# A change to a kernel

A Trainium2 kernel in raw Bass. Each change is traced through the code before it is run; then its result is given, and at the end why.

## The inputs

From the reference program:

~~~python
D_MODEL = 1024
BATCH = 1
SEQ = 256
DEPTH = 1
D_RNN = D_MODEL
N_RNN_BLOCKS = 8
RNN_BLOCK = D_RNN // N_RNN_BLOCKS
RNN_CONV_W = 4
LRU_C = 8.0
D_CONF = D_MODEL
CONF_CONV_W = 31
N_GROUPS = 4
EXPERTS_PER_GROUP = 8
N_EXPERTS = N_GROUPS * EXPERTS_PER_GROUP
TOP_K_IN_GROUP = 2
D_EXPERT = 256
RMS_EPS = 1e-6
LN_EPS = 1e-5
SPLITS = (D_RNN, 2 * D_RNN, 2 * D_RNN + D_CONF, 2 * D_RNN + 2 * D_CONF,
          2 * D_RNN + 2 * D_CONF + D_MODEL)
D_IN_PROJ = 2 * D_RNN + 2 * D_CONF + 2 * D_MODEL
kernel_name = "hawk_conformer_hmoe_block"
_drawn_inputs = setup_inputs
def setup_inputs(seed: int = 0) -> dict:
    key = jax.random.key(seed)
    ks = jax.random.split(key, 24)
    f32 = jnp.float32
    L = DEPTH
    def nrm(k, shape, scale):
        return jax.random.normal(k, shape, f32) * scale
    a0 = jax.random.uniform(ks[6], (L, D_RNN), f32, 0.9, 0.999)
    return {
        "x": jax.random.normal(ks[0], (BATCH, SEQ, D_MODEL), f32),
        "g_mix": 1.0 + nrm(ks[1], (L, D_MODEL), 0.01),
        "w_in": nrm(ks[2], (L, D_MODEL, D_IN_PROJ), D_MODEL ** -0.5),
        "rnn_conv_w": nrm(ks[3], (L, RNN_CONV_W, D_RNN), RNN_CONV_W ** -0.5),
        "rnn_conv_b": nrm(ks[4], (L, D_RNN), 0.01),
        "lru_w_r": nrm(ks[5], (L, N_RNN_BLOCKS, RNN_BLOCK, RNN_BLOCK), RNN_BLOCK ** -0.5),
        "lru_b_r": nrm(ks[7], (L, N_RNN_BLOCKS, RNN_BLOCK), 0.01),
        "lru_w_i": nrm(ks[8], (L, N_RNN_BLOCKS, RNN_BLOCK, RNN_BLOCK), RNN_BLOCK ** -0.5),
        "lru_b_i": nrm(ks[9], (L, N_RNN_BLOCKS, RNN_BLOCK), 0.01),
        "lru_a_param": jnp.log(a0) - jnp.log1p(-a0),
        "w_rnn_out": nrm(ks[10], (L, D_RNN, D_MODEL), D_RNN ** -0.5),
        "conf_conv_w": nrm(ks[11], (L, CONF_CONV_W, D_CONF), CONF_CONV_W ** -0.5),
        "conf_conv_b": nrm(ks[12], (L, D_CONF), 0.01),
        "conf_ln_g": 1.0 + nrm(ks[13], (L, D_CONF), 0.01),
        "conf_ln_b": nrm(ks[14], (L, D_CONF), 0.01),
        "w_conf_out": nrm(ks[15], (L, D_CONF, D_MODEL), D_CONF ** -0.5),
        "w_out": nrm(ks[16], (L, D_MODEL, D_MODEL), D_MODEL ** -0.5),
        "g_ffn": 1.0 + nrm(ks[17], (L, D_MODEL), 0.01),
        "w_group_router": nrm(ks[18], (L, D_MODEL, N_GROUPS), D_MODEL ** -0.5),
        "b_group_router": nrm(ks[19], (L, N_GROUPS), 0.01),
        "w_expert_router": nrm(ks[20], (L, D_MODEL, N_EXPERTS), D_MODEL ** -0.5),
        "b_expert_router": nrm(ks[21], (L, N_EXPERTS), 0.01),
        "w_gate": nrm(ks[22], (L, N_EXPERTS, D_MODEL, D_EXPERT), D_MODEL ** -0.5),
        "w_up": nrm(ks[23], (L, N_EXPERTS, D_MODEL, D_EXPERT), D_MODEL ** -0.5),
        "w_down": nrm(jax.random.fold_in(key, 99), (L, N_EXPERTS, D_EXPERT, D_MODEL), D_EXPERT ** -0.5),
        "g_final": 1.0 + nrm(jax.random.fold_in(key, 100), (D_MODEL,), 0.01),
    }
def setup_inputs(seed=0):
    import zlib
    import numpy as np
    out = dict(_drawn_inputs(seed))
    spreads = {}
    factors = {'g_mix': 12.03,
     'rnn_conv_b': 8.801,
     'lru_b_r': 36.98,
     'lru_b_i': 29.551,
     'conf_ln_g': 200.0,
     'conf_ln_b': 200.0,
     'b_group_router': 21.568,
     'b_expert_router': 64.0,
     'g_final': 181.31,
     'conf_conv_b': 8.0,
     'g_ffn': 8.0}
    for name, (base, spread) in spreads.items():
        noise = np.random.default_rng([zlib.crc32(name.encode()), seed]).standard_normal(out[name].shape)
        drawn = base * np.exp(spread * noise) if base else spread * noise
        out[name] = __import__('jax').numpy.asarray(drawn.astype(out[name].dtype))
    for name, factor in factors.items():
        out[name] = (out[name] * factor).astype(out[name].dtype)
    return out
~~~

## The kernel

This version passes the check below. Parts that the changes do not touch are left out, as marked.

~~~python
import itertools
from contextlib import ExitStack
import concourse.bass as bass
from concourse import mybir
F32 = mybir.dt.float32
F32R = mybir.dt.float32r
BF16 = mybir.dt.bfloat16
I32 = mybir.dt.int32
ALU = mybir.AluOpType
ACT = mybir.ActivationFunctionType
ENG = mybir.EngineType
AX = mybir.AxisListType.X
P = 128
T = 256
TC = T // P
D = 1024
KC = D // P
CONVW = 31
# ... lines 19 to 22 left out
NG = 4
NE = 32
PER_GROUP = NE // NG
FE = 256
FC = FE // P
SLOTS = 64
QUAD = 4
PANEL = 2048
# ... lines 31 to 52 stand in the diff
FIXED_UNITS = FIXED // QUAD * QUAD_UNITS
SPAN_UNITS = NE // QUAD // SPANS * QUAD_UNITS
def rows_quad(quad):
# ... lines 56 to 81 stand in the diff
R_GMIX, R_RCB, R_RCW, R_BR, R_BI, R_A, R_CCB, R_LNG, R_LNB, R_GFFN, R_CCW = 0, 1, 2, 6, 7, 8, 9, 10, 11, 12, 13
NROW = R_CCW + CONVW
def bcast(ap, axis, n):
    shape = list(ap.shape)
    shape[axis] = n
    return ap.broadcast_to(shape)
def build(nc, x, g_mix, w_in, rnn_conv_w, rnn_conv_b, lru_w_r, lru_b_r, lru_w_i, lru_b_i, lru_a_param,
          w_rnn_out, conf_conv_w, conf_conv_b, conf_ln_g, conf_ln_b, w_conf_out, w_out, g_ffn,
          w_group_router, b_group_router, w_expert_router, b_expert_router, w_gate, w_up, w_down,
          g_final, out):
    stack = ExitStack()
    mixer_mem = ExitStack()
    def sb(name, shape, dt=F32, where=None):
        return (where or stack).enter_context(nc.sbuf_tensor(name, shape, dt))
# ... lines 96 to 101 left out
    def sem(name):
        return stack.enter_context(nc.semaphore(name))
    with stack:
        ps = stack.enter_context(nc.psum_tensor("ps", [P, 8, 512], F32))
        with ExitStack() as alias:
            ring = sb("ring", [P, 2 * LOW, PANEL], F32, alias)
        ring_r = sb("ring_r", [P, 2 * LOW, PANEL], F32R)
        with ExitStack() as alias:
            hres = sb("hres", [P, TC, D], F32, alias)
            actT = sb("actT", [P, KC, T], F32, alias)
        extra = sb("extra", [P, 2, PANEL])
# ... lines 113 to 134 stand in the diff
        capacity = sb("capacity", [P, MAX_ROUNDS - 1])
        selT = sb("selT", [P, 2, T], F32R)
        wslot = sb("wslot", [P, 2])
        ssp = sb("ssp", [P, TC, SEG])
        u_hi = sb("u_hi", [P, KC, T], F32R, mixer_mem)
        u_lo = sb("u_lo", [P, KC, T], F32R, mixer_mem)
        MIXER = [("bufB", 0), ("bufG", 0), ("cpad", CONVW - 1), ("bufC", 0), ("bufD", 0), ("gateB", 0),
                 ("bufA", RNNW - 1), ("gateA", 0)]
        with ExitStack() as alias:
            bufB, bufG, cpad, bufC, bufD, gateB, bufA, gateA = (
                sb(name, [P, KC, T + pad], F32, alias) for name, pad in MIXER)
        _, bufG_r, cpad_r, bufC_r, _, _, bufA_r, gateA_r = (
            sb(name + "_r", [P, KC, T + pad], F32R, mixer_mem) for name, pad in MIXER)
        vecs = bufB[0:NROW, 0:4, :].rearrange("p a b -> p (a b)")
        gmix = bufD[0:KC, 0, 0:P]
        diag = bufG[:, 0, :]
# ... lines 151 to 173 stand in the diff
        sgate = sb("sgate", [P, FE], F32, moe_mem)
        with ExitStack() as alias:
# ... lines 176 to 182 stand in the diff
        router_in = sem("router_in")
        gffn_in = sem("gffn_in")
        gfin_in = sem("gfin_in")
        mixw_full = [sem(f"mixw_full{i}") for i in range(SEG)]
        ex_full = [sem(f"ex_full{i}") for i in range(RING)]
# ... lines 188 to 245 left out
        act_hT = sem("act_hT")
        dve_gw = sem("dve_gw")
        pe_logit = sem("pe_logit")
# ... lines 249 to 256 stand in the diff
        dve_mask = sem("dve_mask")
        dve_rank = sem("dve_rank")
        pe_rankT = sem("pe_rankT")
        dve_comb = sem("dve_comb")
# ... lines 261 to 268 left out
        pe_gather = sem("pe_gather")
        act_xslot = sem("act_xslot")
# ... lines 271 to 308 left out
        group_ps = ps[:, 7, T + TC * (NG + NE):T + TC * (NG + NE) + TC * NG].rearrange("p (t g) -> p t g", t=TC)
# ... lines 310 to 314 left out
            return ps[:, m % LRU_BANKS, 0:T]
        def gate_acc(i, j):
            return ps[:, 4 + i % 2, j * T:(j + 1) * T]
# ... lines 318 to 332 stand in the diff
        def pairs_done(b):
            return block_experts(b)[0] // 2 if b < BLOCKS else PAIRS
        def slot_kn(t, s):
            return t[:, s, :].rearrange("p (k n) -> p k n", k=KC)
        param_rows = [(R_GMIX, g_mix), (R_CCW, conf_conv_w[0]), (R_RCW, rnn_conv_w[0]), (R_RCB, rnn_conv_b),
                      (R_CCB, conf_conv_b), (R_GFFN, g_ffn),
                      (R_BR, lru_b_r.rearrange("l h j -> l (h j)")),
# ... lines 340 to 371 stand in the diff
                else:
                    sp.wait_ge(pe_down, pair + (2 if part == DOWN_ROWS else second + 1))
            def placed(at):
                return nc.values_load(order_e[0:1, bass.ds(at, 1)], engines=[ENG.SP], min_val=0, max_val=NE - 1)
            order = [(seg, p) for p in range(SEG) for seg in (SEG_CVAL, SEG_CGATE)]
            order += [(seg, p) for seg in (SEG_RNN, SEG_GELU, SEG_GA, SEG_GB, 6, 7, 8) for p in range(SEG)]
            for k in range(NMIX):
                if k >= SEG:
                    sp.wait_ge(pe_chunk, KC + 2 * (k - SEG + 1))
                seg, p = order[k]
                if seg < 6:
                    src = win_v[:, :, seg * D + p * PN: seg * D + (p + 1) * PN]
                else:
                    src = tail_v[seg - 6][:, :, p * PN:(p + 1) * PN]
# ... lines 386 to 390 left out
                else:
                    sp.dma_start(slot_kn(ring, MIX_SLOT + k % SEG), src).then_inc(mixw_full[k % SEG], 16)
                if k == HALVED - 1:
                    for r, v in param_parts:
                        sp.dma_start(vecs[r:r + v.shape[0], :], v).then_inc(vec_in, 16)
                if k == 5:
                    for w, v in enumerate((lru_w_r, lru_w_i)):
                        sp.dma_start(lruw[:, w, :, :], v[0].rearrange("h i j -> i h j")).then_inc(lruw_in, 16)
                if k == K_GB:
                    sp.dma_start(wrt[:, :, 0:NG], rows_by_chunk(w_group_router[0])).then_inc(router_in, 16)
# ... lines 401 to 424 stand in the diff
                experts = unit_places(n) if n < FIXED_UNITS else [placed(e) for e in unit_places(n)]
                place_free(0, n)
                load_unit(n, experts=experts)
            sp.wait_ge(rounds_ready, 1)
            n_rounds = nc.values_load(rounds[0:1, 0:1], engines=[ENG.SP], min_val=1, max_val=MAX_ROUNDS)
            with loop(ENG.SP, 1, n_rounds * SPANS) as i:
                for n in range(SPAN_UNITS):
                    experts = [placed(i % SPANS * (NE // SPANS) + e) for e in unit_places(n)]
                    place_free(i, n)
                    load_unit(n, experts=experts)
            sp.wait_ge(pe_gu, n_rounds * PAIRS)
            sp.dma_start(gfin, bcast(g_final.rearrange("(a d) -> a d", a=1), 0, P)).then_inc(gfin_in, 16)
            for tc in range(TC):
                for half in range(2):
                    cols = slice(half * D // 2, (half + 1) * D // 2)
                    if (tc, half) == LAST_OUT:
                        sp.wait_ge(gp_out, 1)
                    else:
                        sp.wait_ge(dve_out, 2 * tc + half + 1)
                    sp.dma_start(out_v[:, tc, cols], hres[:, tc, cols]).then_inc(out_done, 16)
            sp.wait_ge(out_done, 16 * 2 * TC)
        @block.gpsimd
        def _(gp):
            n = [0]
            def link(ins):
                n[0] += 1
                ins.then_inc(gp_step, 1)
                gp.wait_ge(gp_step, n[0])
            link(gp.memset(ident[:, :], 0.0))
            link(gp.memset(ones[:, :], 1.0))
            link(gp.affine_select(out=ident[:, :], in_=ident[:, :], compare_op=ALU.not_equal, fill=1.0, base=0,
                                  pattern=[[-1, P]], channel_multiplier=1))
            gp.memset(stat[:, 21:22], RMS_EPS).then_inc(gp_eps, 1)
            link(gp.memset(ones_b[:, :], 1.0))
            link(gp.affine_select(out=tri_b[:, :], in_=ones_b[:, :], compare_op=ALU.is_gt, fill=0.0, base=0,
                                  pattern=[[1, P]], channel_multiplier=-1))
            link(gp.memset(stat[:, 20:21], LN_EPS))
            link(gp.memset(bufA[:, :, 0:RNNW - 1], 0.0))
            link(gp.memset(cpad[:, :, 0:CONVW - 1], 0.0))
            link(gp.iota(iota_s[:, :], pattern=[[1, SLOTS]], base=1, channel_multiplier=0,
                         allow_small_or_imprecise_dtypes=True))
            link(gp.iota(desc[:, :], pattern=[[-1, NE]], base=NE, channel_multiplier=0,
                         allow_small_or_imprecise_dtypes=True))
            for kind, width in enumerate((SLOTS, SLOTS // 2)):
# ... lines 469 to 480 stand in the diff
                    link(gp.memset(place_slots[:, GROUP_PLACE[u]:GROUP_PLACE[u + 1]], float(SLOTS)))
            rank_first = 0
            for first, last in RANK_PLACES:
                link(gp.iota(place_d[:, first:last], pattern=[[-1, last - first]], base=NE - rank_first,
                             channel_multiplier=0, allow_small_or_imprecise_dtypes=True))
                rank_first += last - first
            link(gp.iota(capacity[:, :], pattern=[[SLOTS // 2, MAX_ROUNDS - 1]], base=SLOTS // 2, channel_multiplier=0,
                         allow_small_or_imprecise_dtypes=True))
            link(gp.iota(place_k[:, 0:1], pattern=[[0, 1]], base=0, channel_multiplier=1,
                         allow_small_or_imprecise_dtypes=True))
            link(gp.memset(place_k[:, 1:2], -1.0))
            link(gp.affine_select(out=place_k[:, 1:2], in_=place_k[:, 1:2], compare_op=ALU.is_ge, fill=0.0,
                                  base=-FIXED, pattern=[[0, 1]], channel_multiplier=1))
            link(gp.iota(place_k[:, 2:3], pattern=[[0, 1]], base=NE, channel_multiplier=-1,
                         allow_small_or_imprecise_dtypes=True))
            gp.affine_select(out=place_k[:, 2:3], in_=place_k[:, 2:3], compare_op=ALU.is_ge, fill=float(NE - FIXED),
                             base=FIXED, pattern=[[0, 1]], channel_multiplier=-1).then_inc(gp_place, 1)
            for k in POOL_LO:
                gp.wait_ge(act_whi, SPLIT.index(k) + 1)
                for part in range(WLO_PARTS):
                    cols = slice(part * PANEL // WLO_PARTS, (part + 1) * PANEL // WLO_PARTS)
# ... lines 502 to 513 stand in the diff
        @block.scalar
        def _(act):
            act.dma_start(gmix, g_mix.rearrange("a (c p) -> (a c) p", p=P)).then_inc(gmix_in, 16)
# ... lines 517 to 526 left out
            act.activation(stat[:, 4:6], stat[:, 0:2], ACT.Sqrt, scale=1.0 / D, bias=stat[:, 21:22]).then_inc(act_std, 1)
            act.wait_ge(dve_gmix, 1)
            for c in range(KC):
                act.wait_ge(pe_uT, c // 2 + 1)
                act.activation(actT[:, c, :], ps[:, 4 + c // 2, c % 2 * T:(c % 2 + 1) * T], ACT.Copy,
                               scale=lsc[:, 6, c:c + 1]).then_inc(act_xg, 1)
            for b in range(4):
                act.wait_ge(dve_uT, b + 1)
                act.activation(uT_pair(u_hi, b), uT_pair(u_full, b), ACT.Copy).then_inc(act_evac, 2)
# ... lines 536 to 544 left out
            def weight_hi(k):
                act.wait_ge(mixw_full[k % SEG], 16 * (k // SEG + 1))
                act.activation(ring_r[:, HI_SLOT + k % SEG, :], ring[:, MIX_SLOT + k % SEG, :], ACT.Copy
                               ).then_inc(act_whi, 1)
            def take_panel(k, func, dst, chunks=(0, 1)):
                for m in [2 * k + j for j in chunks]:
                    c = m % KC
                    act.wait_ge(pe_chunk, KC + m + 1)
                    act.activation(dst[:, c, 0:T], ps[:, m % 4, 0:T], func).then_inc(act_evac, 1)
# ... lines 554 to 666 left out
            act.activation(lnw[:, 2, :], ps[:, 5, 0:T], ACT.Sqrt, scale=1.0 / D, bias=stat[:, 20:21]).then_inc(act_sq, 1)
# ... lines 668 to 670 left out
            for h, half in enumerate(C_HALVES):
                for c in C_CHUNKS[h]:
                    act.activation(bufC[:, c, :], cpad[:, c, CONVW - 1:], ACT.Silu, scale=par[:, c, R_LNG:R_LNG + 1],
                                   bias=par[:, c, R_LNB:R_LNB + 1]).then_inc(act_silu, 1)
                act.wait_ge(act_silu, (h + 1) * KC // 2)
                act.activation(cpad_r[:, half, 0:T], bufC[:, half, :], ACT.Copy).then_inc(act_split, 1)
# ... lines 677 to 679 left out
            for p in range(SEG):
                weight_hi(K_YB + 2 + p)
                for c in (2 * p, 2 * p + 1):
                    act.wait_ge(dve_yb, 2 * c + 2)
                    act.activation(bufA_r[:, c, 0:T], gateA[:, c, :], ACT.Copy).then_inc(act_split, 1)
# ... lines 685 to 694 left out
            def take_hT(p):
                for c in (2 * p, 2 * p + 1):
                    act.wait_ge(pe_hT, c + 1)
                    act.activation(actT[:, c, :], ps[:, c % 2, 0:T], ACT.Copy).then_inc(act_hT, 1)
            ready(ACT.Sqrt, 1)
            for p in range(SEG):
# ... lines 701 to 705 left out
            take_hT(SEG - 1)
            act.wait_ge(dve_rstd2, 1)
            act.wait_ge(dve_hg, 2 * SEG)
# ... lines 709 to 719 stand in the diff
            act.activation(stat[:, 2:4], stat[:, 8:10], ACT.Exp).then_inc(act_rexp, 1)
            def weighted_hi(pair, downs, weights):
                act.wait_ge(pe_down, downs)
                act.wait_ge(dve_ws, weights)
                act.activation(y_hi[:, :], ps[:, 6:8, :].rearrange("p a b -> p (a b)"), ACT.Copy,
                               scale=wslot[:, pair:pair + 1]).then_inc(act_yhi, 1)
            count = count_register(ENG.Activation)
            with loop(ENG.Activation, 0, count) as r:
# ... lines 728 to 744 stand in the diff
                        if pair == 0:
                            weighted_hi(0, r * PAIRS + pairs_done(2 * u + 1), r * NE + 2 * pairs_done(2 * u + 1))
                act.wait_ge(dve_ws, (r + 1) * NE)
                for half in range(2):
                    act.wait_ge((pe_down_half, pe_down)[half], (r + 1) * PAIRS)
                    act.activation(y_hi[:, half * 512:(half + 1) * 512], ps[:, 6 + half, :], ACT.Copy,
                                   scale=wslot[:, 1:2]).then_inc(act_yhi, 1)
# ... lines 752 to 758 stand in the diff
            act.wait_ge(act_fssq, 1)
            act.activation(stat[:, 4:5], stat[:, 0:1], ACT.Sqrt, scale=1.0 / D, bias=stat[:, 21:22]).then_inc(act_fstd, 1)
            act.wait_ge(dve_fin, 1)
            act.activation(stat[:, 5:6], stat[:, 1:2], ACT.Sqrt, bias=stat[:, 21:22]).then_inc(act_fstd, 1)
            act.wait_ge(dve_fin, 3)
            act.activation(last_cols, ps[:, 3, :], ACT.Copy, scale=stat[:, 7:8]).then_inc(act_last, 1)
        @block.vector
        def _(v):
# ... lines 767 to 771 left out
            def link(ins):
                v.wait_ge(dve_step, step(ins))
            def weight_lo(k):
                v.wait_ge(act_whi, SPLIT.index(k) + 1)
                v.tensor_tensor(ring_r[:, MIX_SLOT + k % SEG, :], ring[:, MIX_SLOT + k % SEG, :],
                                ring_r[:, HI_SLOT + k % SEG, :].bitcast(F32), ALU.subtract).then_inc(dve_wlo, 1)
            def operand_lo(count, lo, full, hi):
                v.wait_ge(act_split, count - 1)
                v.tensor_tensor(lo, full, hi.bitcast(F32), ALU.subtract).then_inc(dve_split, 1)
# ... lines 781 to 801 left out
            for half, hi_sem, lo_sem in ((0, act_whi_early, dve_wlo_early), (1, act_whi, dve_wlo)):
                cols = slice(half * PANEL // 2, (half + 1) * PANEL // 2)
                v.wait_ge(hi_sem, 1)
                v.tensor_tensor(ring_r[:, MIX_SLOT + 1, cols], ring[:, MIX_SLOT + 1, cols],
                                ring_r[:, HI_SLOT + 1, cols].bitcast(F32), ALU.subtract).then_inc(lo_sem, 1)
            v.wait_ge(pe_par, 1)
            v.tensor_copy(par[:, :, :].rearrange("p k r -> p (k r)"), par_ps).then_inc(par_ready, 1)
# ... lines 809 to 881 left out
            def sum_chunks(src):
                v.tensor_reduce(lnw[:, 1, :], src.rearrange("p c t -> p t c"), AX, ALU.add).then_inc(dve_chunks, 1)
# ... lines 884 to 889 left out
            for h, half in enumerate(C_HALVES):
                cols = slice(h * D, (h + 1) * D)
# ... lines 892 to 908 left out
            v.tensor_tensor(centred, centred, bcast(lnw[:, 0:1, :], 1, KC), ALU.mult).then_inc(dve_norm, 1)
# ... lines 910 to 914 left out
            for p in range(SEG):
# ... lines 916 to 921 left out
                    operand_lo(6 + c, gateA_r[:, c, :], gateA[:, c, :], bufA_r[:, c, 0:T])
                weight_lo(K_YB + 2 + p)
            def ffn_gain(p):
# ... lines 925 to 931 stand in the diff
                for tc in range(TC):
                    v.wait_ge(pe_wout, 2 * p + tc + 1)
                    hcol = hres[:, tc, p * PN:(p + 1) * PN]
                    v.tensor_tensor(hcol, hcol, ps[:, 4 + tc, 0:PN], ALU.add).then_inc(dve_h, 1)
                if p == 1:
                    v.wait_ge(gffn_in, 16)
                    v.wait_ge(router_in, 64)
                    for c in range(KC):
                        v.tensor_scalar(wrt[:, c, :], wrt[:, c, :], par[:, c, R_GFFN:R_GFFN + 1], None, ALU.mult
# ... lines 941 to 944 left out
            v.wait_ge(act_ssq, TC + 2 * SEG)
            link(v.tensor_reduce(stat[:, 0:2], ssp[:, :, :], AX, ALU.add))
            v.tensor_scalar(stat[:, 2:4], stat[:, 0:2], 1.0 / D, RMS_EPS, ALU.mult, ALU.add).then_inc(dve_var, 1)
# ... lines 948 to 953 left out
            for tc in range(TC):
                last = step(v.scalar_tensor_tensor(out=logit_ps[:, tc, :], in0=ps[:, 2 + tc, 0:NG + NE],
                                                   scalar=stat[:, 6 + tc:7 + tc], in1=brt[:, :],
                                                   op0=ALU.mult, op1=ALU.add))
            v.wait_ge(dve_step, last)
# ... lines 959 to 966 left out
            is_top, q_e, first, rest, rank_in, q_2 = (route_ps[:, a, :, :] for a in (0, 1, 2, 3, 4, 1))
            kept, first_in, second = (rt[:, a, :, :] for a in (4, 11, 8))
# ... lines 969 to 975 left out
            v.tensor_tensor(rt[:, 0, :, 0:NG], gl, bcast(col(12), 2, NG), ALU.subtract).then_inc(dve_route, 1)
# ... lines 977 to 1015 left out
            for tc in range(TC):
                last = step(v.scalar_tensor_tensor(out=rank_in[:, tc, :], in0=ps[:, 6, NE * tc:NE * (tc + 1)],
# ... lines 1018 to 1021 left out
            def fill_sel(u, ranks):
                first, n = group_places(u)
# ... lines 1024 to 1160 left out
        def _(pe):
# ... lines 1162 to 1223 left out
            def split_panel(k, x_hi, x_lo, before, operand=None):
# ... lines 1225 to 1229 left out
                for m in (2 * k, 2 * k + 1):
                    before(m)
                    cols = slice((m % 2) * P, (m % 2 + 1) * P)
# ... lines 1233 to 1283 left out
            def h_transposes(p):
                for c in (2 * p, 2 * p + 1):
                    if c >= 2:
                        pe.wait_ge(act_hT, c - 1)
                    for tc in range(TC):
                        pe.wait_ge(dve_h, 2 * p + tc + 1)
                        last = pe.transpose(ps[:, c % 2, tc * P:(tc + 1) * P], hres[:, tc, c * P:(c + 1) * P],
                                            ident[:, :])
                    last.then_inc(pe_hT, 1)
            def logits(p):
                for c in (2 * p, 2 * p + 1):
                    pe.wait_ge(act_hT, c + 1)
                    for tc in range(TC):
                        last = pe.matmul(ps[:, 2 + tc, 0:NG + NE], actT[:, c, tc * P:(tc + 1) * P], wrt[:, c, :],
# ... lines 1298 to 1318 left out
            logits(SEG - 1).then_inc(pe_logit, 1)
            pe.wait_ge(gp_step, 16)
            pe.wait_ge(gp_place, 1)
            for b in range(4):
# ... lines 1323 to 1326 left out
                last = pe.matmul(ps[:, b, :], ident[:, :], hres[:, b // 2, b % 2 * 512:(b % 2 + 1) * 512],
                                 start=True, stop=False, skip_group_check=True)
            last.then_inc(pe_h_in, 1)
# ... lines 1330 to 1339 left out
            for tc in range(TC):
                last = pe.transpose(ps[0:NE, 7, tc * P:(tc + 1) * P], rt[:, 11, tc, :], ident[:, :])
            last.then_inc(pe_rankT, 1)
            keep_warm(1)
            def place_ranks():
# ... lines 1345 to 1347 left out
                for tc in range(TC):
                    pe.matmul(ranks_ps[:, tc * NE:(tc + 1) * NE], rankT0[:, tc * P:(tc + 1) * P],
                              place[:, 2, :], start=True, stop=True)
                pe.matmul(rankT_ps, place[:, 2, :], rankT0[:, :], start=True, stop=True).then_inc(pe_place, 1)
            def scatter(pair, y, halves=(0, 1), stop=False):
                for nn in halves:
                    for tc in range(TC):
                        last = pe.matmul(ps[:, 2 * tc + nn, :], selT[:, pair, tc * P:(tc + 1) * P],
# ... lines 1356 to 1379 stand in the diff
                    b = 2 * u + pair
                    first, count = block_experts(b)
                    width = P // count
                    if pair == 1:
                        pe.wait_ge(act_hidT, g * 2 + 1)
                    seconds = range(2) if count == QUAD else (pair,)
                    at_end = u == GROUPS - 1 and pair == 1
                    if at_end:
                        pe.wait_ge(dve_selT, g + 1)
# ... lines 1389 to 1410 stand in the diff
                                         start=(tc == 0), stop=(tc == TC - 1))
                    last.then_inc(pe_ws, 1)
                    if pair == 1:
                        pe.wait_ge(dve_selT, g + 1)
                    if b:
                        scatter(1 - pair, y_hi)
                    pe.wait_ge(dve_hid, g * 2 + (pair + 1))
                    for f in range(FC):
                        last = pe.transpose(ps[:, 4, f * P:(f + 1) * P], hid[:, f * P:(f + 1) * P], ident[:, :])
                    last.then_inc(pe_hidT, 1)
                    if b:
                        scatter(1 - pair, y_lo)
# ... lines 1423 to 1444 stand in the diff
                                                 start=(f == 0), stop=(f == FC - 1), skip_group_check=True)
                            if f == FC - 1:
                                last.then_inc((pe_down_half, pe_down)[nn], count // 2)
            count = count_register(ENG.PE)
            with loop(ENG.PE, 0, count) as i:
# ... lines 1450 to 1454 left out
                for half in range(2):
                    pe.wait_ge(act_yhi, i * ROUND_COPIES + (BLOCKS + half))
                    scatter(1, y_hi, halves=(half,))
                for half in range(2):
                    pe.wait_ge(dve_ylo, i * ROUND_COPIES + (BLOCKS + half))
# ... lines 1460 to 1464 left out
def kernel(**inputs):
# ... lines 1466 to 1470 left out
    for name in _INS:
        a = np.ascontiguousarray(inputs[name])
        arrays[f"in_{name}"] = a
        args.append(nc.dram_tensor(f"in_{name}", a.shape, mybir.dt.from_np(a.dtype), kind="ExternalInput").ap())
# ... lines 1475 to 1479 left out
~~~

## The check

Each version is built for the chip and then run in the instruction-level simulator with its race detector on. The run must end, and the outputs must be finite and agree with the reference within bounds. A version can fail by a data race, a semaphore race, a deadlock, NaN or inf, wrong values, a read of memory that it has not written, or a refusal by the build. The simulator fills memory that was never written with NaN and refuses most reads of bytes that still belong to an earlier tile.

## Change 1, to the kernel above

~~~diff
--- before.py
+++ after.py
@@ -31,22 +31,21 @@
 PN = PANEL // KC
 SEG = D // PN
 NMIX = 9 * SEG
-UNITS = 6
-RING = 10
+RING = 22
 PAIRS = NE // 2
-WIDE_GROUP = (False, True, False, True, False)
+WIDE_GROUP = (False, False, True, True, False)
 WIDE_EXPERTS = QUAD * sum(WIDE_GROUP)
 NEXT = 2 * QUAD
 GROUPS = len(WIDE_GROUP)
 BLOCKS = 2 * GROUPS
 GROUP_PLACE = [0, *itertools.accumulate(QUAD if wide else 2 * QUAD for wide in WIDE_GROUP)]
 FIXED = 8
-RANK_PLACES = [(0, 8), (8, 12), (20, 24), (12, 20), (24, 32)]
+RANK_PLACES = [(0, 8), (16, 24), (8, 16), (24, 32)]
 NARROW_FIXED = slice(0, FIXED)
 ROUND_COPIES = BLOCKS + 1
 LAST_OUT = (TC - 1, 1)
 MAX_ROUNDS = T // (SLOTS // 2)
-QUAD_UNITS = 6
+QUAD_UNITS = 12
 ROWS_QUAD = 3
 GATE, UP, DOWN_ROWS, DOWN = range(4)
 SPANS = 2
@@ -56,26 +55,28 @@
     return quad % (SPAN_UNITS // QUAD_UNITS) == ROWS_QUAD
 def quad_part(n):
     quad, m = divmod(n, QUAD_UNITS)
-    return quad, (GATE, UP, DOWN_ROWS if rows_quad(quad) else DOWN)[m // 2], m % 2
+    return quad, (GATE, UP, DOWN_ROWS if rows_quad(quad) else DOWN)[m // 4], m // 2 % 2, m % 2
 def unit_places(n):
-    quad, part, second = quad_part(n)
+    quad, part, second, j = quad_part(n)
     if part == DOWN_ROWS:
-        return [QUAD * quad + j for j in range(QUAD)]
-    return [QUAD * quad + 2 * second + j for j in range(2)]
+        return [QUAD * quad + 2 * j, QUAD * quad + 2 * j + 1]
+    return [QUAD * quad + 2 * second + j]
 def landed(n):
-    return sum(16 * (4 if quad_part(m)[1] == DOWN_ROWS else 2) for m in range(n % RING, n + 1, RING))
+    return sum(16 * len(unit_places(m)) for m in range(n % RING, n + 1, RING))
 def last_in(slot):
     return slot + (SPAN_UNITS - 1 - slot) // RING * RING
 def group_places(u):
     return GROUP_PLACE[u], GROUP_PLACE[u + 1] - GROUP_PLACE[u]
 SECOND = 512.0
 LOW = 6
+HIGH = 18
+GAIN_PLACE, OUT_PLACE = RING - 2, RING - 1
 K_RNN, K_GELU, K_GA, K_GB, K_YA, K_YB, K_WOUT = (n * SEG for n in range(2, 9))
 SPLIT = list(range(1, NMIX))
 POOL_LO = list(range(2, K_YB + 1)) + [K_WOUT + 2, K_WOUT + 3]
 DVE_LO = [k for k in SPLIT if k not in POOL_LO]
 HI_SLOT, MIX_SLOT = SEG, 2 * SEG
-GFIN_SLOT = 4
+GFIN_SLOT = 8
 HALVED = 2
 LRU_BANKS = 6
 WLO_PARTS = 2
@@ -113,22 +114,17 @@
         with ExitStack() as alias:
             hidT = sb("hidT", [P, FC, P], F32, alias)
             place = sb("place", [NE, 3, NE], F32, alias)
-        par = sb("par", [P, KC, NROW])
         ident = sb("ident", [P, P])
         ones = sb("ones", [P, P])
         tri_b = sb("tri_b", [P, P], BF16)
         ones_b = sb("ones_b", [P, P], BF16)
-        with ExitStack() as alias:
-            rankT0 = sb("rankT0", [NE, T], F32, alias)
-            order_e = sb("order_e", [1, NE], I32, alias)
-        wrt = sb("wrt", [P, KC, NG + NE])
-        brt = sb("brt", [P, NG + NE])
+        order_e = sb("order_e", [1, NE], I32)
         stat = sb("stat", [P, 22])
         rounds = sb("rounds", [P, 1], I32)
         iota_s = sb("iota_s", [P, SLOTS])
         desc = sb("desc", [P, NE])
         slot_no = sb("slot_no", [P, 2])
-        block_row = sb("block_row", [NE, BLOCKS, P], BF16)
+        ident_b = sb("ident_b", [NE, NE], BF16)
         place_k = sb("place_k", [NE, 3])
         place_d = sb("place_d", [NE, NE])
         place_slots = sb("place_slots", [P, NE + NEXT])
@@ -151,23 +147,26 @@
         lruw = gateB[:, :, :].rearrange("p (w a) (h j) -> p w (a h) j", w=2, h=2)
         lsc = sb("lsc", [P, 8, KC], F32, mixer_mem)
         lnw = sb("lnw", [P, 3, T], F32, mixer_mem)
+        par = sb("par", [P, KC, NROW], F32, mixer_mem)
+        wrt = sb("wrt", [P, KC, NG + NE], F32, mixer_mem)
+        brt = sb("brt", [P, NG + NE], F32, mixer_mem)
         mixer_mem.close()
         moe_mem = stack
-        ring_high = sb("ring_high", [P, 2 * (RING - 1 - LOW), PANEL], F32, moe_mem)
+        ring_high = sb("ring_high", [P, HIGH - 2 * LOW, PANEL], F32, moe_mem)
         rank = sb("rank", [P, TC, NE + NEXT], F32, moe_mem)
         comb_hl = sb("comb_hl", [P, TC, NE, 2], F32R, moe_mem)
         place_c = sb("place_c", [NE, 3], F32, moe_mem)
         with ExitStack() as alias:
             gffn = sb("gffn", [P, D], F32, alias)
-        hn_hi = sb("hn_hi", [P, TC, D], F32R, moe_mem)
-        with ExitStack() as alias:
-            hg = sb("hg", [P, TC, D], F32, alias)
-        hn_lo = sb("hn_lo", [P, TC, D], F32R, moe_mem)
-        xslot = sb("xslot", [P, KC, QUAD * SLOTS], F32, moe_mem)
+        ring_gain = sb("ring_gain", [P, PANEL], F32, moe_mem)
+        hn = sb("hn", [P, TC, D], F32, moe_mem)
+        ring_out = sb("ring_out", [P, PANEL], F32, moe_mem)
+        xslot = sb("xslot", [P, KC, P], F32, moe_mem)
         with ExitStack() as alias:
             rt = sb("rt", [P, 12, TC, NE], F32, alias)
             logit = sb("logit", [P, TC, NG + NE], F32, alias)
             mask = sb("mask", [P, TC, NE], BF16, alias)
+            rankT0 = sb("rankT0", [NE, T], F32, alias)
         y_hi = sb("y_hi", [P, D], F32R, moe_mem)
         y_lo = sb("y_lo", [P, D], F32R, moe_mem)
         sel = sb("sel", [P, TC, QUAD * SLOTS], F32R, moe_mem)
@@ -176,7 +175,7 @@
             secondT = sb("secondT", [NE, T], F32, alias)
         hid = sb("hid", [P, FE], F32, moe_mem)
         rankT = sb("rankT", [NE, T], BF16, moe_mem)
-        gfin = ring[:, 2 * GFIN_SLOT, 0:D]
+        gfin = ring[:, GFIN_SLOT, 0:D]
         x_in = [sem(f"x_in{tc}") for tc in range(TC)]
         vec_in = sem("vec_in")
         lruw_in = sem("lruw_in")
@@ -249,8 +248,6 @@
         dve_rstd2 = sem("dve_rstd2")
         dve_hg = sem("dve_hg")
         act_scaled = sem("act_scaled")
-        act_hn = sem("act_hn")
-        gp_hn = sem("gp_hn")
         dve_route = sem("dve_route")
         act_rexp = sem("act_rexp")
         pe_rank = sem("pe_rank")
@@ -318,15 +315,22 @@
         def rnn_acc(i, j):
             return ps[:, 4 + i % 2, j * T:(j + 1) * T]
         u_full = bufC
+        GATHERS = KC // 2 + 2
+        def first_gather(c):
+            return ps[:, 4 + c % 2, 0:2 * P]
         def uT_pair(t, b):
             return t[:, 2 * b:2 * b + 2, :].rearrange("p a b -> p (a b)")
         def by_stride(row):
             return row.rearrange("p (k a) -> p a k", k=KC)
         def unit(n):
             u = n % RING
-            if u == RING - 1:
-                return extra
-            return ring[:, 2 * u:2 * u + 2, :] if u < LOW else ring_high[:, 2 * (u - LOW):2 * (u - LOW) + 2, :]
+            if u == GAIN_PLACE:
+                return ring_gain[:, :]
+            if u == OUT_PLACE:
+                return ring_out[:, :]
+            if u >= HIGH:
+                return extra[:, u - HIGH, :]
+            return ring[:, u, :] if u < 2 * LOW else ring_high[:, u - 2 * LOW, :]
         def block_experts(b):
             first, n = group_places(b // 2)
             return first + b % 2 * n // 2, n // 2
@@ -340,32 +344,31 @@
                       (R_BI, lru_b_i.rearrange("l h j -> l (h j)")), (R_A, lru_a_param),
                       (R_LNG, conf_ln_g), (R_LNB, conf_ln_b)]
         param_parts = [(r + a, v[a:min(a + 16, v.shape[0]), :]) for r, v in param_rows for a in range(0, v.shape[0], 16)]
-        last_cols = xslot[:, 4:6, :].rearrange("p a b -> p (a b)")
+        last_cols = hn[:, 1, 0:512]
         moments = logit[:, 0, 0:12].rearrange("p (h a) -> p h a", h=2)
         block = stack.enter_context(nc.Block())
         @block.sync
         def _(sp):
             for tc in range(TC):
                 sp.dma_start(hres[:, tc, :], x_v[:, tc, :]).then_inc(x_in[tc], 16)
-            def load_unit(n, quarters=range(4), experts=None):
-                _, part, second = quad_part(n)
+            def load_unit(n, experts=None):
+                _, part, second, _ = quad_part(n)
                 experts = experts or unit_places(n)
                 dst, full = unit(n), ex_full[n % RING]
-                for quarter in quarters:
-                    j = quarter // 2
-                    if part == DOWN_ROWS:
-                        src = w_down[0, bass.ds(experts[quarter], 1), :, :].rearrange("a (f p) n -> p (a f) n", p=P)
-                        sp.dma_start(dst[:, j, quarter % 2 * D:(quarter % 2 + 1) * D], src[:, second, :]).then_inc(full, 16)
-                    elif quarter % 2 == 0:
-                        src = {GATE: w_gate, UP: w_up, DOWN: w_down}[part][0, bass.ds(experts[j], 1), :, :]
-                        sp.dma_start(dst[:, j, :], src.rearrange("a (p k) n -> p (a k n)", p=P)).then_inc(full, 16)
+                if part == DOWN_ROWS:
+                    for j in range(2):
+                        src = w_down[0, bass.ds(experts[j], 1), :, :].rearrange("a (f p) n -> p (a f) n", p=P)
+                        sp.dma_start(dst[:, j * D:(j + 1) * D], src[:, second, :]).then_inc(full, 16)
+                else:
+                    src = {GATE: w_gate, UP: w_up, DOWN: w_down}[part][0, bass.ds(experts[0], 1), :, :]
+                    sp.dma_start(dst, src.rearrange("a (p k) n -> p (a k n)", p=P)).then_inc(full, 16)
             def place_free(span, n):
                 if n >= RING:
                     n -= RING
                 else:
                     n = last_in(n)
                     span -= 1
-                quad, part, second = quad_part(n)
+                quad, part, second, _ = quad_part(n)
                 pair = span * (PAIRS // SPANS) + 2 * quad
                 if part < DOWN_ROWS:
                     sp.wait_ge((pe_gu_half, pe_gu)[part], pair + second + 1)
@@ -401,24 +404,29 @@
                     sp.dma_start(wrt[:, :, NG:], rows_by_chunk(w_expert_router[0])).then_inc(router_in, 16)
                     sp.dma_start(brt[:, 0:NG], bcast(b_group_router, 0, P)).then_inc(router_in, 16)
                     sp.dma_start(brt[:, NG:], bcast(b_expert_router, 0, P)).then_inc(router_in, 16)
-                if K_RNN <= k < K_GA:
-                    load_unit((k - K_RNN) // 4, ((k - K_RNN) % 4,))
-                if K_YB - 1 <= k < K_WOUT - 1:
-                    load_unit(LOW, (k - K_YB + 1,))
+                if K_RNN <= k < K_GA and (k - K_RNN) % 2 == 0:
+                    load_unit((k - K_RNN) // 2)
+                if k in (K_YB - 1, K_YB + 1):
+                    load_unit(2 * LOW + (k - K_YB + 1) // 2)
                 if K_WOUT - 1 <= k <= K_WOUT:
                     if k == K_WOUT - 1:
                         sp.wait_ge(dve_chunks, 2)
-                    load_unit(LOW + 1, (2 * (k - K_WOUT + 1),))
+                    load_unit(2 * LOW + 2 + k - K_WOUT + 1)
             sp.wait_ge(pe_chunk, KC + 8 * KC)
             sp.wait_ge(dve_yb, 1)
             sp.dma_start(gffn[:, :], bcast(g_ffn, 0, P)).then_inc(gffn_in, 16)
-            load_unit(LOW + 2)
-            for p in (1, 3):
+            for n in (2 * LOW + 4, 2 * LOW + 5):
+                load_unit(n)
+            for p in range(SEG):
                 sp.wait_ge(pe_wout, 2 * (p + 1))
-                for s in (HI_SLOT + p, MIX_SLOT + p):
-                    load_unit(s // 2)
+                for n in (HI_SLOT + p, MIX_SLOT + p):
+                    load_unit(n)
+            load_unit(OUT_PLACE)
+            sp.wait_ge(dve_hg, 2 * SEG)
+            load_unit(GAIN_PLACE)
             sp.wait_ge(pe_h_in, 1)
-            load_unit(RING - 1)
+            for n in (HIGH, HIGH + 1):
+                load_unit(n)
             for n in range(RING, SPAN_UNITS):
                 if n == FIXED_UNITS:
                     sp.wait_ge(dve_order, 1)
@@ -469,12 +477,9 @@
                 for first in range(0, P, width):
                     link(gp.iota(slot_no[first:first + width, kind:kind + 1], pattern=[[0, 1]], base=1,
                                  channel_multiplier=1, allow_small_or_imprecise_dtypes=True))
-            link(gp.memset(block_row[:, :, :], 0.0))
-            for b in range(BLOCKS):
-                first, count = block_experts(b)
-                rows = block_row[:, b, :].rearrange("q (h s) -> q h s", h=count)
-                link(gp.affine_select(out=rows, in_=rows, compare_op=ALU.not_equal, fill=1.0, base=-first,
-                                      pattern=[[-1, count], [0, P // count]], channel_multiplier=1))
+            link(gp.memset(ident_b[:, :], 0.0))
+            link(gp.affine_select(out=ident_b[:, :], in_=ident_b[:, :], compare_op=ALU.not_equal, fill=1.0, base=0,
+                                  pattern=[[-1, NE]], channel_multiplier=1))
             link(gp.memset(place_slots[:, :], float(SLOTS // 2)))
             for u in range(GROUPS):
                 if WIDE_GROUP[u]:
@@ -502,12 +507,6 @@
                     gp.tensor_tensor(ring_r[:, MIX_SLOT + k % SEG, cols], ring[:, MIX_SLOT + k % SEG, cols],
                                      ring_r[:, HI_SLOT + k % SEG, cols].bitcast(F32), ALU.subtract
                                      ).then_inc(gp_wlo, 1)
-            for half in range(2):
-                cols = slice(half * D // 2, (half + 1) * D // 2)
-                for tc in range(TC):
-                    gp.wait_ge(act_hn, half * TC + tc + 1)
-                    gp.tensor_tensor(hn_lo[:, tc, cols], hg[:, tc, cols], hn_hi[:, tc, cols].bitcast(F32),
-                                     ALU.subtract).then_inc(gp_hn, 1)
             gp.wait_ge(gfin_in, 16)
             gp.wait_ge(act_last, 1)
             gp.tensor_tensor(hres[:, TC - 1, 512:], last_cols, gfin[:, 512:], ALU.mult).then_inc(gp_out, 1)
@@ -709,11 +708,8 @@
             for half in range(2):
                 cols = slice(half * D // 2, (half + 1) * D // 2)
                 for tc in range(TC):
-                    act.activation(hg[:, tc, cols], hg[:, tc, cols], ACT.Copy, scale=stat[:, 6 + tc:7 + tc]
+                    act.activation(hn[:, tc, cols], hn[:, tc, cols], ACT.Copy, scale=stat[:, 6 + tc:7 + tc]
                                    ).then_inc(act_scaled, 1)
-                for tc in range(TC):
-                    act.wait_ge(act_scaled, half * TC + tc + 1)
-                    act.activation(hn_hi[:, tc, cols], hg[:, tc, cols], ACT.Copy).then_inc(act_hn, 1)
             act.wait_ge(dve_route, 1)
             act.activation(rt[:, 1, :, 0:NG], rt[:, 0, :, 0:NG], ACT.Exp).then_inc(act_rexp, 1)
             act.wait_ge(dve_route, 2)
@@ -728,17 +724,25 @@
                 for u in range(GROUPS):
                     g = r * GROUPS + u
                     for c in range(KC // 2):
-                        act.wait_ge(pe_gather, g * (KC // 2) + (c + 1))
-                        act.activation(xslot[:, 2 * c:2 * c + 2, :].rearrange("p a b -> p (a b)"), ps[:, 4 + c % 2, :],
+                        act.wait_ge(pe_gather, g * GATHERS + (c + 1))
+                        act.activation(xslot[:, 2 * c:2 * c + 2, :].rearrange("p a b -> p (a b)"), first_gather(c),
                                        ACT.Copy).then_inc(act_xslot, 1)
+                    def second_slots(half):
+                        act.wait_ge(pe_gather, g * GATHERS + (KC // 2 + 1 + half))
+                        act.activation(xslot[:, KC // 2 * half:KC // 2 * (half + 1), :].rearrange("p a b -> p (a b)"),
+                                       ps[:, 7, :], ACT.Copy).then_inc(act_xslot, 1)
                     if u:
                         weighted_hi(1, r * PAIRS + pairs_done(2 * u), r * NE + 2 * pairs_done(2 * u))
                     for pair in range(2):
                         act.wait_ge(pe_gu, r * PAIRS + pairs_done(2 * u + pair + 1))
                         act.activation(sgate[:, :], ps[:, 4, 0:FE], ACT.Silu).then_inc(act_sg, 1)
+                        if pair == 0:
+                            second_slots(0)
                         act.wait_ge(pe_hidT, g * 2 + (pair + 1))
                         act.activation(hidT[:, :, :].rearrange("p a b -> p (a b)"), ps[:, 4, 0:FE], ACT.Copy
                                        ).then_inc(act_hidT, 1)
+                        if pair == 0:
+                            second_slots(1)
                         if u == 0 and pair == 0:
                             act.wait_ge(rounds_ready, 1)
                             nc.regs_mov(count, nc.values_load(rounds[0:1, 0:1], engines=[ENG.Activation], min_val=1, max_val=MAX_ROUNDS))
@@ -752,7 +756,7 @@
             n_rounds = nc.snap(count, min_val=1, max_val=MAX_ROUNDS)
             ready(ACT.Sqrt, 2)
             act.wait_ge(pe_scat, n_rounds * (2 * ROUND_COPIES))
-            act.activation(xslot[:, 0:4, :].rearrange("p a b -> p (a b)"),
+            act.activation(hn[:, 0, :],
                            ps[:, 0:2, :].rearrange("p a b -> p (a b)"), ACT.Square,
                            accum_out=stat[:, 0:1]).then_inc(act_fssq, 1)
             act.wait_ge(gp_eps, 1)
@@ -925,7 +929,7 @@
                 for tc in range(TC):
                     v.wait_ge(dve_h, 2 * p + tc + 1)
                     cols = slice(p * PN, (p + 1) * PN)
-                    v.tensor_tensor(by_stride(hg[:, tc, :])[:, cols.start // KC:cols.stop // KC, :],
+                    v.tensor_tensor(by_stride(hn[:, tc, :])[:, cols.start // KC:cols.stop // KC, :],
                                     hres[:, tc, cols].rearrange("p (a k) -> p a k", k=KC),
                                     gffn[:, cols].rearrange("p (a k) -> p a k", k=KC), ALU.mult).then_inc(dve_hg, 1)
             for p in range(SEG):
@@ -1356,24 +1360,32 @@
                                          y[:, nn * 512:(nn + 1) * 512], start=False, stop=stop,
                                          skip_group_check=True)
                 last.then_inc(pe_scat, 1)
-            pe.wait_ge(gp_hn, TC)
+            pe.wait_ge(act_scaled, TC)
             def mixture_step(i, u):
                 g = i * GROUPS + u
-                def block_unit(b, part, second):
+                def block_unit(b, part, second, j):
                     n = block_experts(b)[0] // QUAD * QUAD_UNITS
-                    n += [quad_part(n + m)[1:] for m in range(QUAD_UNITS)].index((part, second))
+                    n += [quad_part(n + m)[1:] for m in range(QUAD_UNITS)].index((part, second, j))
                     span, n = i * SPANS + n // SPAN_UNITS, n % SPAN_UNITS
                     pe.wait_ge(ex_full[n % RING], span * landed(last_in(n % RING)) + landed(n))
                     return unit(n)
+                def gather(dst, pair, c):
+                    for tc in range(TC):
+                        last = pe.matmul(dst, hn[:, tc, c * P:(c + 1) * P],
+                                         sel[:, tc, pair * P:(pair + 1) * P].bitcast(F32),
+                                         start=(tc == 0), stop=(tc == TC - 1))
+                    return last
+                def second_slots(half):
+                    for c in range(KC // 2 * half, KC // 2 * (half + 1)):
+                        last = gather(ps[:, 7, c % 4 * P:(c % 4 + 1) * P], 1, c)
+                    last.then_inc(pe_gather, 1)
                 pe.wait_ge(dve_sel, g + 1)
                 for c in range(KC):
                     if c >= 4 and c % 2 == 0:
-                        pe.wait_ge(act_xslot, g * (KC // 2) + (c // 2 - 1))
+                        pe.wait_ge(act_xslot, g * GATHERS + (c // 2 - 1))
                     if c == KC // 2:
-                        pe.wait_ge(gp_hn, 2 * TC)
-                    for t, (part, tc) in enumerate([(a, b) for a in (hn_hi, hn_lo) for b in range(TC)]):
-                        last = pe.matmul(ps[:, 4 + c // 2 % 2, c % 2 * T:(c % 2 + 1) * T], part[:, tc, c * P:(c + 1) * P],
-                                         sel[:, tc, :], start=(t == 0), stop=(t == 2 * TC - 1))
+                        pe.wait_ge(act_scaled, 2 * TC)
+                    last = gather(first_gather(c // 2)[:, c % 2 * P:(c % 2 + 1) * P], 0, c)
                     if c % 2:
                         last.then_inc(pe_gather, 1)
                 for pair in range(2):
@@ -1389,22 +1401,25 @@
                     for part in (GATE, UP):
                         if at_end:
                             keep_warm((24, 28)[part])
-                        w = [block_unit(b, part, second).rearrange("p a (k n) -> p a k n", n=FE) for second in seconds]
+                        w = []
                         for k in range(KC):
                             if pair == 0 and part == 0 and k in (0, KC - 2):
-                                pe.wait_ge(act_xslot, g * (KC // 2) + KC // 2 - (k == 0))
+                                pe.wait_ge(act_xslot, g * GATHERS + KC // 2 - (k == 0))
                             for j in range(count):
+                                if k == 0:
+                                    w.append(block_unit(b, part, seconds[j // 2], j % 2).rearrange("p (k n) -> p k n", n=FE))
                                 last = pe.matmul(ps[width * j:width * (j + 1), 4, part * FE:(part + 1) * FE],
-                                                 xslot[:, k, pair * P + j * width:pair * P + (j + 1) * width],
-                                                 w[j // 2][:, j % 2, k, :], start=(k == 0), stop=(k == KC - 1),
+                                                 xslot[:, k, j * width:(j + 1) * width],
+                                                 w[j][:, k, :], start=(k == 0), stop=(k == KC - 1),
                                                  skip_group_check=True)
                         last.then_inc((pe_gu_half, pe_gu)[part], count // 2)
                         if u == pair == part == 0:
                             place_ranks()
-                    if pair == 0:
-                        pe.wait_ge(dve_comb, 1)
                     if b:
                         pe.wait_ge(dve_ylo, i * ROUND_COPIES + b)
+                    if pair == 0:
+                        second_slots(0)
+                        pe.wait_ge(dve_comb, 1)
                     for tc in range(TC):
                         last = pe.matmul(ps[:, 6, 0:2 * count], sel[:, tc, pair * P:(pair + 1) * P],
                                          comb_hl[:, tc, first:first + count, :].rearrange("p a b -> p (a b)"),
@@ -1423,22 +1438,32 @@
                     if pair == 0:
                         pe.wait_ge(dve_rankT, 1)
                         for a in range(2):
-                            last = pe.matmul(ps[:, 5, a * T:(a + 1) * T], block_row[:, 2 * u + a, :], rankT[:, :],
-                                             start=True, stop=True)
+                            e, n = block_experts(2 * u + a)
+                            for j in range(n):
+                                last = pe.matmul(ps[P // n * j:P // n * (j + 1), 5, a * T:(a + 1) * T],
+                                                 bcast(ident_b[:, e + j:e + j + 1], 1, P // n), rankT[:, :],
+                                                 start=True, stop=True, skip_group_check=True)
                         last.then_inc(pe_bc, 1)
+                        pe.wait_ge(act_xslot, g * GATHERS + (KC // 2 + 1))
+                        second_slots(1)
                     pe.wait_ge(act_hidT, g * 2 + (pair + 1))
                     pe.wait_ge(dve_ws, i * NE + 2 * pairs_done(b + 1))
                     by_pair = not rows_quad(first // QUAD)
-                    if by_pair:
-                        w = [block_unit(b, DOWN, second)[:, j, :] for second in seconds for j in range(2)]
+                    w = []
                     for f in range(FC):
                         if not by_pair:
-                            rows = block_unit(b, DOWN_ROWS, f)
-                            w = [rows[:, (first + j) % QUAD // 2, (first + j) % 2 * D:((first + j) % 2 + 1) * D]
-                                 for j in range(count)]
+                            w = []
                         at = f * D if by_pair else 0
                         for nn in range(2):
+                            if pair == f == 0 and nn == 1:
+                                pe.wait_ge(act_xslot, (g + 1) * GATHERS)
                             for j in range(count):
+                                if len(w) == j:
+                                    if by_pair:
+                                        w.append(block_unit(b, DOWN, seconds[j // 2], j % 2))
+                                    else:
+                                        e = (first + j) % QUAD
+                                        w.append(block_unit(b, DOWN_ROWS, f, e // 2)[:, e % 2 * D:(e % 2 + 1) * D])
                                 last = pe.matmul(ps[width * j:width * (j + 1), 6 + nn, :],
                                                  hidT[:, f, width * j:width * (j + 1)],
                                                  w[j][:, at + nn * 512:at + (nn + 1) * 512],
~~~

### Trace

Step 1. Hunks in order.
- Constants: `RING = 22`, `QUAD_UNITS = 12`, `WIDE_GROUP` and `RANK_PLACES` reordered, `GFIN_SLOT = 8`.
- Unit helpers: `quad_part` returns a fourth field, and a unit is one 8 KiB panel.
- Memory: `par`, `wrt`, `brt` move to `mixer_mem`; `rankT0` joins the `rt` alias; `order_e` stands alone; `ident_b` replaces `block_row`; `ring_gain`, `hn`, `ring_out` and a halved `xslot` appear; `hn_hi`, `hn_lo`, `hg` go.
- Semaphores `act_hn`, `gp_hn` go.
- SP: loads per unit, new order of first loads.
- Pool: `ident_b` setup, the `hn_lo` block removed.
- ACT: scales `hn` only, adds `second_slots`; final scratch moves to `hn`.
- DVE: gain goes to `hn`.
- PE: fp32 gather, second half through bank 7, broadcast by `ident_b`, lazy weight waits.

Step 2. Places. `GROUP_PLACE` becomes 0, 8, 16, 20, 24, 32. Ranks 0-7 go to 0-8, ranks 8-15 to 16-24 (the wide places), the rest to 8-16 and 24-32. Every place is covered once, and the `NEXT` = 8 extra columns still match group 0. `rows_quad` holds for quads 3 and 7, which are blocks 3 and 9, both with count 4.

Step 3. Unit decode. Unit 0 is (0, GATE, 0, 0), unit 7 (0, UP, 1, 1), unit 44 (3, DOWN_ROWS, 0, 0), unit 47 (3, DOWN_ROWS, 1, 1). A rows unit issues two DMAs, worth 32, and `unit_places` has length 2, so `landed` adds 32. Others issue one, 16. PE asks for `(part, second, j)`; wide block 5 has first 18, quad 4, `seconds=(1,)`, and `seconds[j // 2]` with j below 2 is 1. Rows use e//2 for the unit and e%2 for the half, matching the load.

Step 4. Does the ring deadlock? Unit 22 waits for unit 0, gate of quad 0; unit 24 waits also for `dve_order`, which follows `place_ranks` in block 0, whose weights are loaded. Middle: unit 34 (quad 2, m 10) waits for unit 12, gate of quad 1, used earlier. At the span wrap unit 0 takes slot 0, whose `last_in` is 44: `pe_down >= pair + 2`, 8 in span 0. Blocks 0 to 3 provide 8 without a unit of the next span. Each reload waits for consumption, so two generations cannot fill one `ex_full` together.

Step 5. First loads. SEG is 4. k = 8, 10, 12, 14 load units 0-3; k = 27, 29 load 12, 13; k = 31, 32 load 14, 15; then 16, 17; then pairs 4+p, 8+p; then 21, 20, 18, 19. All 22 appear once. Units 4+p and 8+p wait for `pe_wout >= 2*(p+1)`, after panel p of the output product has been read, hi and lo.

Step 6. Addresses relative to `u_hi`. Mixer: bufC 41920, bufD 50112, gateB 58304, bufA 66496, gateA 74784, lsc 82976, lnw 83232, par 86304, wrt 87712, brt 88864, end 89008. Later set, to padding: ring_high 0-49152, ring_gain about 50016-58208, hn to 66400, ring_out to 74592, xslot to 78688, y_hi to 82784, y_lo to 86880, sel to 88928, sgate to 89952, then hid and rankT to about 91488. The late set grows about 4 KiB while the permanent set loses about 6 KiB, so the total shrinks.

Step 7. New overlaps. `ring_out` covers bufA; its load comes after `pe_wout >= 8`, when the products reading `bufA_r` are complete. `ring_gain` covers `gffn` and bufD; its load follows `sp.wait_ge(dve_hg, 2 * SEG)`, all eight gain reads. `sel` lies on `par` and `wrt`; its filling needs ranks, which need logits, which follow the last use of `wrt`. `sgate` overlaps the tail of `brt`; its printed write follows `pe_gu`, well past the logit step. Whether an unprinted instruction uses `sgate` or `sel` as early scratch cannot be seen.

Step 8. `rankT0` now spans about 82176-83200, under y_hi and y_lo. Its last printed reads are in `place_ranks`, block 0. `weighted_hi` waits for `pe_down`, raised after that in PE order, and the Trainium skill's TensorE page states matmuls complete in program order. The earlier alias with `order_e` shows it was dead afterwards. That closes for the first round.

Step 9. Gather counts. GATHERS is 6: four first pairs and two halves on both PE and ACT. At g = 0, c = 4 waits for 1 and c = 6 for 2, so banks 4 and 5 are read before reuse. At k = 6 PE waits for 4. `second_slots(0)` raises `pe_gather` to 5 after all gate and up matmuls of pair 0; ACT may then overwrite xslot chunks 0-3. PE waits for `act_xslot` 5 before the second half, then for 6 before bank 7 takes the down product. The latter also covers pair 1's xslot reads. For g = 4 these are 29 and 30, the same pattern.

Step 10. Does ACT reach them? Its order is sgate, half 0, hidT, half 1, then `rounds_ready`. PE's order is gate/up, half 0, weights, hid transposes, broadcast, half 1, down. No cycle appears; PE's wait for 6 is met before ACT waits on `rounds_ready`.

Step 11. Bank 7 is the sharp place. For b > 0 PE waits `dve_ylo >= i*ROUND_COPIES + b`, so block b-1 was read by DVE, and by ACT since y_lo follows y_hi. For b = 0, i > 0, the round tail waits both halves. For b = 0, i = 0, `second_slots(0)` runs before `dve_comb`. The rank transposes in bank 7 were copied to `rankT0` before `place_ranks`, and `group_ps` belongs to the earlier group choice. The banks of `ranks_ps`, `rankT_ps` and `route_ps` are left out; were one of them bank 7, DVE could still be reading it. No printed line shows that.

Step 12. Four groups in bank 7 each use start; a start clears bits, not data, and each earlier group is complete. That holds for the two broadcast halves in bank 5 too.

Step 13. Broadcast. `ident_b[:, e+j]` repeated 32 or 64 times is a [32, M] bf16 stationary operand with step 0; outputs start at 0/32/64/96 or 0/64. All use row group 0 and distinct column tiles. It selects place e+j for partitions P//n*j, the mapping of the old `block_row`. The setup is linked before `gp_place`, on which PE waits. PE's `gp_step` 16 still falls after the same sixteen early links.

Step 14. fp32 gather: hn and `sel.bitcast(F32)` are both fp32, the selection is 0/1, and PE waits `act_scaled` 2, then 4 at c = 4, matching the column halves. No precision is lost.

Step 15. End. `gfin` uses slot 8, last unit 30, an UP unit, covered by `pe_gu >= n_rounds * PAIRS`. Units 18 and 19 cover hres and actT; their last contents are UP units of quad 7, read before the final scatter. The scratch in `hn` is written after `pe_scat`.

Step 16. No fault is established. The riskiest access is the bank 7 gather, closed in later blocks by `pe.wait_ge(dve_ylo, ...)` and before the down product by `pe.wait_ge(act_xslot, (g + 1) * GATHERS)`; block 0 rests partly on unseen bank assignments. The forecast is a pass, with a bank 7 race or early scratch on moved parameters as the residual risk.

Verdict before the run: it passes the check (chance of passing: 71 in 100).

### Result

The version read memory that it had not written, or went out of bounds.

~~~text
RuntimeError: Attempt to read data for sbuf tensor ident (id: 13) accessed memory that's potentially conflicting with
  - hidT (line 96, 
~~~

## Trying a fix

The message, cut after `hidT (line 96,`, says that a read of `ident` touches bytes that `hidT` also claims. The block `with ExitStack() as alias:` frees `hidT` (1024 bytes) and `place` (384) as it closes, so the next allocation starts at the address of `hidT`. Before the change that was `par`: 8 chunks x 44 rows x 4 bytes = 1408, exactly both tensors. Moving `par` to `mixer_mem` puts `ident` and `ones` (512 each) under `hidT`, and `tri_b` and half of `ones_b` under `place`. All four are constants, and `ident` is still read by the block transposes. The repair here gives the pair bytes of their own. Allocating both on the main stack protects all four; restoring `par` would undo the move. The similar pair on `wrt` was already rehoused: `order_e` stands alone and `rankT0` joined `rt`.

~~~diff
--- before.py
+++ after.py
@@ -112,7 +112,6 @@
             actT = sb("actT", [P, KC, T], F32, alias)
         extra = sb("extra", [P, 2, PANEL])
-        with ExitStack() as alias:
-            hidT = sb("hidT", [P, FC, P], F32, alias)
-            place = sb("place", [NE, 3, NE], F32, alias)
+        hidT = sb("hidT", [P, FC, P])
+        place = sb("place", [NE, 3, NE])
         ident = sb("ident", [P, P])
         ones = sb("ones", [P, P])
~~~

The pair no longer shares bytes with any constant. Every later address shifts by 1408, a multiple of 32, so relative overlaps stay. The printed permanent set becomes about 120832 bytes and the late set ends 91488 above it: 212320 against about 208 KiB usable. That is about 416 more than the passing version, so space is tight but should hold. Hidden second faults, chiefly early scratch or bank 7 in block 0, weigh more. Chance of passing: 77 in 100.

The patched version passed the check.

The pass confirms that giving `hidT` and `place` bytes of their own removes the refusal, and that the longer layout still fits; the patched version was not run on a chip. The patch cures the fault and adds no waits. It gives back 1408 of the 5088 bytes per partition that the change freed in the permanent set. Allocating `hidT` beside `hid` in `moe_mem` instead would take the same 1024 bytes there. The run shows no fault in bank 7.

## Why change 1 failed

The deciding rule is that tensors of a closed stack give their bytes to the next allocation. It comes from the code and is borne out by the runs. Before the change the tensor on those bytes held mixer parameters, which were dead by the time that the aliases were written.

PE transposes `hid` with `ident`, ACT copies the result into `hidT[:, :, :]`, and the transposes of pair 1 in group 0 read `ident` again. That is likely the read reported. A chip would likely be harmed too (not run): the code orders the copy before those transposes, which then take hidden activations as an operand instead of the identity.

The trace in hindsight. No step visited the block `hidT = sb("hidT", [P, FC, P], F32, alias)`. Step 1 recorded "`par`, `wrt`, `brt` move to `mixer_mem`", and step 7 checked overlaps only in the region where the moved tensors arrived, never what they left uncovered. The context line `ident = sb("ident", [P, P])`, now directly after the alias block, showed the new neighbour, and step 15 used the same mechanism for `extra` over `hres` and `actT`.

Step 8's "The earlier alias with `order_e` shows it was dead afterwards" is false. Tensors in one open stack lie side by side: 1024 + 128 = 1152 bytes, exactly `wrt`. That was a hint of the same pattern.

Step 6's "about 6 KiB" is about 5: 1408 + 1152 + 144 + 2560 leave, and 64 arrives for `ident_b` and 128 for `order_e`, before padding.

To carry over. When the allocations that follow a closed alias stack change, add up the aliased tensors' bytes and check which tensors now slide under them, and whether those must outlive the aliases' writes.
